# Post-mixer norm on the output projection: squares summed by ScalarE straight from PSUM, gain product by VectorE straight from PSUM

A Trainium2 kernel in raw Bass, reviewed for correctness before it was run.

## The reference

~~~python
import jax
import jax.numpy as jnp
from jax import lax
import numpy as np
D_MODEL = 1024
BATCH = 1
SEQ = 256
DEPTH = 2
CTX_LEN = 256
GRID_W = 64
EPS = 1e-6
MLA_HEADS = 4
MLA_Q_RANK = 256
MLA_KV_RANK = 128
MLA_NOPE = 64
MLA_ROPE = 32
MLA_V = 64
ROPE_BASE = 10000.0
Q_BLOCK = 128
NA_HEADS = 4
NA_DIM = 64
NA_KR = 8
NA_KC = 16
ML_HEADS = 4
ML_QK = 64
ML_V = 128
ML_CHUNK = 128
N_EXPERTS = 16
D_EXPERT = 1024
EC_FACTOR = 2
MLA_W = MLA_HEADS * MLA_V
NA_W = NA_HEADS * NA_DIM
ML_W = ML_HEADS * ML_V
IN_SIZES = (MLA_Q_RANK, MLA_KV_RANK, MLA_ROPE,
            NA_W, NA_W, NA_W,
            ML_HEADS * ML_QK, ML_HEADS * ML_QK, ML_W, ML_W, 4 * ML_HEADS,
            3 * D_MODEL)
D_IN = sum(IN_SIZES)
kernel_name = 'hybrid_mla_natten_mlstm_ecmoe_diffusion'
def rmsnorm(x, g):
    xf = x.astype(jnp.float32)
    xf = xf * lax.rsqrt(jnp.mean(jnp.square(xf), axis=-1, keepdims=True) + EPS)
    return (xf * g.astype(jnp.float32)).astype(x.dtype)
def split_in(z):
    offs = np.cumsum(IN_SIZES)[:-1].tolist()
    return jnp.split(z, offs, axis=-1)
def rope_2d(n):
    t = jnp.arange(n)
    pos = jnp.stack([t // GRID_W, t % GRID_W], axis=-1).astype(jnp.float32)
    nf = MLA_ROPE // 4
    inv = ROPE_BASE ** (-jnp.arange(nf, dtype=jnp.float32) / nf)
    ang = pos[..., None] * inv
    return jnp.cos(ang), jnp.sin(ang)
def apply_rope_2d(x, cos, sin):
    xs = x.reshape(x.shape[:-1] + (2, 2, MLA_ROPE // 4))
    x1, x2 = xs[..., 0, :], xs[..., 1, :]
    cos, sin = cos.astype(x.dtype), sin.astype(x.dtype)
    out = jnp.stack([x1 * cos - x2 * sin, x1 * sin + x2 * cos], axis=-2)
    return out.reshape(x.shape)
def mla_queries(cq, g_q, w_uq, cos, sin):
    q = jnp.einsum('bnr,rhe->bnhe', rmsnorm(cq, g_q), w_uq)
    q_nope, q_rope = q[..., :MLA_NOPE], q[..., MLA_NOPE:]
    if cos is not None:
        q_rope = apply_rope_2d(q_rope, cos[:, None], sin[:, None])
    return jnp.concatenate([q_nope, q_rope], axis=-1)
def mla_keys_values(ckv, kr, g_kv, w_ukv, cos, sin):
    kv = jnp.einsum('bnr,rhe->bnhe', rmsnorm(ckv, g_kv), w_ukv)
    k_nope, v = kv[..., :MLA_NOPE], kv[..., MLA_NOPE:]
    if cos is not None:
        kr = apply_rope_2d(kr, cos, sin)
    k_rope = jnp.broadcast_to(kr[:, :, None, :], k_nope.shape[:3] + (MLA_ROPE,))
    return jnp.concatenate([k_nope, k_rope], axis=-1), v
def block_attention(q, k, v):
    B, n, H, E = q.shape
    scale = E ** -0.5
    qb = jnp.moveaxis(q.reshape(B, n // Q_BLOCK, Q_BLOCK, H, E), 1, 0)
    def one_block(q_blk):
        s = jnp.einsum('bqhe,bkhe->bhqk', q_blk, k).astype(jnp.float32) * scale
        p = jax.nn.softmax(s, axis=-1).astype(v.dtype)
        return jnp.einsum('bhqk,bkhv->bqhv', p, v)
    o = lax.map(one_block, qb)
    return jnp.moveaxis(o, 0, 1).reshape(B, n, H, v.shape[-1])
def neighbourhood_attention(q, k, v, k_ctx, v_ctx, rpb):
    B, n, H, d = q.shape
    rows = n // GRID_W
    kr = min(NA_KR, rows)
    scale = d ** -0.5
    grid = lambda t: t.reshape(B, rows, GRID_W, H, d)
    qg, kg, vg = grid(q), grid(k), grid(v)
    cols = jnp.arange(GRID_W)
    col_idx = jnp.clip(cols - NA_KC // 2, 0, GRID_W - NA_KC)[:, None] + jnp.arange(NA_KC)[None, :]
    dc = col_idx - cols[:, None]
    n_loc = kr * NA_KC
    def one_row(r):
        rs = jnp.clip(r - kr // 2, 0, rows - kr)
        q_r = lax.dynamic_index_in_dim(qg, r, axis=1, keepdims=False)
        k_win = lax.dynamic_slice_in_dim(kg, rs, kr, axis=1)[:, :, col_idx]
        v_win = lax.dynamic_slice_in_dim(vg, rs, kr, axis=1)[:, :, col_idx]
        dr = rs + jnp.arange(kr) - r
        bias = rpb[:, dr[:, None, None] + NA_KR - 1, dc[None] + NA_KC - 1]
        bias = jnp.transpose(bias, (0, 2, 1, 3)).reshape(H, GRID_W, n_loc).astype(jnp.float32)
        s_loc = jnp.einsum('bwhd,biwjhd->bhwij', q_r, k_win).reshape(B, H, GRID_W, n_loc)
        s_ctx = jnp.einsum('bwhd,bchd->bhwc', q_r, k_ctx)
        s = jnp.concatenate([s_loc.astype(jnp.float32) * scale + bias,
                             s_ctx.astype(jnp.float32) * scale], axis=-1)
        p = jax.nn.softmax(s, axis=-1).astype(v.dtype)
        p_loc = p[..., :n_loc].reshape(B, H, GRID_W, kr, NA_KC)
        return (jnp.einsum('bhwij,biwjhd->bwhd', p_loc, v_win)
                + jnp.einsum('bhwc,bchd->bwhd', p[..., n_loc:], v_ctx))
    o = lax.map(one_row, jnp.arange(rows))
    return jnp.moveaxis(o, 0, 1).reshape(B, n, H, d)
def mlstm_scan(q, k, v, i_pre, f_pre, state, with_out):
    B, H, n, _ = q.shape
    nc = n // ML_CHUNK
    chunks = lambda t: jnp.moveaxis(t.reshape((B, H, nc, ML_CHUNK) + t.shape[3:]), 2, 0)
    tri = jnp.tril(jnp.ones((ML_CHUNK, ML_CHUNK), dtype=bool))
    def step(carry, inp):
        C, nv, m = carry
        qc, kc, vc, ic, fc = inp
        b = jnp.cumsum(jax.nn.log_sigmoid(fc), axis=-1)
        bL = b[..., -1]
        w_log = bL[..., None] - b + ic
        m_new = jnp.maximum(bL + m, jnp.max(w_log, axis=-1))
        decay = jnp.exp(bL + m - m_new)
        w = jnp.exp(w_log - m_new[..., None])
        C_new = decay[..., None, None] * C + jnp.einsum('bhs,bhsv,bhsk->bhvk', w, vc, kc)
        n_new = decay[..., None] * nv + jnp.einsum('bhs,bhsk->bhk', w, kc)
        new = (C_new, n_new, m_new)
        if not with_out:
            return new, None
        d_log = jnp.where(tri, b[..., :, None] - b[..., None, :] + ic[..., None, :], -jnp.inf)
        inter = b + m[..., None]
        m_t = jnp.maximum(inter, jnp.max(d_log, axis=-1))
        a = jnp.exp(inter - m_t)
        s = jnp.einsum('bhtk,bhsk->bhts', qc, kc) * jnp.exp(d_log - m_t[..., None])
        num = a[..., None] * jnp.einsum('bhvk,bhtk->bhtv', C, qc) + jnp.einsum('bhts,bhsv->bhtv', s, vc)
        den = a * jnp.einsum('bhk,bhtk->bht', nv, qc) + jnp.sum(s, axis=-1)
        h = num / jnp.maximum(jnp.abs(den), jnp.exp(-m_t))[..., None]
        return new, h
    state, hs = lax.scan(step, state, (chunks(q), chunks(k), chunks(v), chunks(i_pre), chunks(f_pre)))
    if not with_out:
        return state, None
    return state, jnp.moveaxis(hs, 0, 2).reshape(B, H, n, ML_V)
def mlstm_bidir(mq, mk, mv, mg, mq_c, mk_c, mv_c, mg_c, b_ml, ctx_out):
    def prep(q, k, v, g):
        B, n, _ = q.shape
        th = lambda t, dd: jnp.transpose(t.reshape(B, n, ML_HEADS, dd), (0, 2, 1, 3)).astype(jnp.float32)
        gates = jnp.transpose((g + b_ml).astype(jnp.float32).reshape(B, n, 4, ML_HEADS), (2, 0, 3, 1))
        return th(q, ML_QK), th(k, ML_QK) * (ML_QK ** -0.5), th(v, ML_V), gates
    q, k, v, g = prep(mq, mk, mv, mg)
    qc, kc, vc, gc = prep(mq_c, mk_c, mv_c, mg_c)
    B = q.shape[0]
    zero = (jnp.zeros((B, ML_HEADS, ML_V, ML_QK), jnp.float32),
            jnp.zeros((B, ML_HEADS, ML_QK), jnp.float32),
            jnp.zeros((B, ML_HEADS), jnp.float32))
    fl = lambda t: jnp.flip(t, axis=2)
    s_f, hc_f = mlstm_scan(qc, kc, vc, gc[0], gc[1], zero, ctx_out)
    _, h_f = mlstm_scan(q, k, v, g[0], g[1], s_f, True)
    s_b, hc_b = mlstm_scan(fl(qc), fl(kc), fl(vc), fl(gc[2]), fl(gc[3]), zero, ctx_out)
    _, h_b = mlstm_scan(fl(q), fl(k), fl(v), fl(g[2]), fl(g[3]), s_b, True)
    h = jnp.transpose(h_f + fl(h_b), (0, 2, 1, 3))
    if not ctx_out:
        return h, None
    return h, jnp.transpose(hc_f + fl(hc_b), (0, 2, 1, 3))
def mlstm_output(h, o, g_ml):
    hn = rmsnorm(h, g_ml.reshape(ML_HEADS, ML_V)).reshape(o.shape[:2] + (ML_W,))
    return hn.astype(o.dtype) * jax.nn.sigmoid(o)
def merge(a, b, m, gates, w_br_mla, w_br_na, w_br_ml, w_out):
    g_a, g_b, g_m = jnp.split(jax.nn.sigmoid(gates), 3, axis=-1)
    flat = lambda t: t.reshape(t.shape[:2] + (-1,))
    y = g_a * (flat(a) @ w_br_mla) + g_b * (flat(b) @ w_br_na) + g_m * (m @ w_br_ml)
    return y @ w_out
def token_mixers(h, hc, w_in, g_q, g_kv, w_uq, w_ukv, rpb, b_ml, g_ml,
                 w_br_mla, w_br_na, w_br_ml, w_out, ctx_out):
    n = h.shape[1]
    (cq, ckv, kr, nq, nk, nv, mq, mk, mv, mo, mg, bg) = split_in(h @ w_in)
    (cq_c, ckv_c, kr_c, nq_c, nk_c, nv_c, mq_c, mk_c, mv_c, mo_c, mg_c, bg_c) = split_in(hc @ w_in)
    cos, sin = rope_2d(n)
    k_c, v_c = mla_keys_values(ckv_c, kr_c, g_kv, w_ukv, None, None)
    k_l, v_l = mla_keys_values(ckv, kr, g_kv, w_ukv, cos, sin)
    a = block_attention(mla_queries(cq, g_q, w_uq, cos, sin),
                        jnp.concatenate([k_c, k_l], axis=1), jnp.concatenate([v_c, v_l], axis=1))
    nh = lambda t: t.reshape(t.shape[:2] + (NA_HEADS, NA_DIM))
    b = neighbourhood_attention(nh(nq), nh(nk), nh(nv), nh(nk_c), nh(nv_c), rpb)
    m, m_c = mlstm_bidir(mq, mk, mv, mg, mq_c, mk_c, mv_c, mg_c, b_ml, ctx_out)
    y = merge(a, b, mlstm_output(m, mo, g_ml), bg, w_br_mla, w_br_na, w_br_ml, w_out)
    if not ctx_out:
        return y, None
    a_c = block_attention(mla_queries(cq_c, g_q, w_uq, None, None), k_c, v_c)
    b_c = block_attention(nh(nq_c), nh(nk_c), nh(nv_c))
    y_c = merge(a_c, b_c, mlstm_output(m_c, mo_c, g_ml), bg_c, w_br_mla, w_br_na, w_br_ml, w_out)
    return y, y_c
def expert_choice_ffn(h, w_router, w1, w3, w2):
    B, n, _ = h.shape
    cap = EC_FACTOR * n // N_EXPERTS
    aff = jax.nn.softmax((h @ w_router).astype(jnp.float32), axis=-1)
    g, idx = lax.top_k(jnp.swapaxes(aff, 1, 2), cap)
    bidx = jnp.arange(B)[:, None, None]
    xs = h[bidx, idx]
    hid = jax.nn.silu(jnp.einsum('becd,edf->becf', xs, w1)) * jnp.einsum('becd,edf->becf', xs, w3)
    y = jnp.einsum('becf,efd->becd', hid, w2) * g[..., None].astype(h.dtype)
    return jnp.zeros_like(h).at[bidx, idx].add(y)
def setup_inputs(seed: int = 0) -> dict:
    key = jax.random.key(seed)
    ks = iter(jax.random.split(key, 32))
    nrm = lambda shape, scale: jax.random.normal(next(ks), shape, jnp.float32) * scale
    L, D = DEPTH, D_MODEL
    f_bias = jnp.linspace(3.0, 6.0, ML_HEADS)
    gate_base = jnp.concatenate([jnp.zeros(ML_HEADS), f_bias, jnp.zeros(ML_HEADS), f_bias])
    return {
        'x': nrm((BATCH, SEQ, D), 1.0),
        'c': nrm((BATCH, D), 1.0),
        'ctx': nrm((BATCH, CTX_LEN, D), 1.0),
        'c_ctx': nrm((D,), 1.0),
        'w_mod': nrm((L, D, 6 * D), 0.5 * D ** -0.5),
        'b_mod': nrm((L, 6 * D), 0.02),
        'g_pre1': 1.0 + nrm((L, D), 0.02),
        'g_post1': 1.0 + nrm((L, D), 0.02),
        'g_pre2': 1.0 + nrm((L, D), 0.02),
        'g_post2': 1.0 + nrm((L, D), 0.02),
        'w_in': nrm((L, D, D_IN), D ** -0.5),
        'g_q': 1.0 + nrm((L, MLA_Q_RANK), 0.02),
        'g_kv': 1.0 + nrm((L, MLA_KV_RANK), 0.02),
        'w_uq': nrm((L, MLA_Q_RANK, MLA_HEADS, MLA_NOPE + MLA_ROPE), MLA_Q_RANK ** -0.5),
        'w_ukv': nrm((L, MLA_KV_RANK, MLA_HEADS, MLA_NOPE + MLA_V), MLA_KV_RANK ** -0.5),
        'rpb': nrm((L, NA_HEADS, 2 * NA_KR - 1, 2 * NA_KC - 1), 0.1),
        'b_ml_gates': gate_base + nrm((L, 4 * ML_HEADS), 0.1),
        'g_ml': 1.0 + nrm((L, ML_W), 0.02),
        'w_br_mla': nrm((L, MLA_W, D), MLA_W ** -0.5),
        'w_br_na': nrm((L, NA_W, D), NA_W ** -0.5),
        'w_br_ml': nrm((L, ML_W, D), ML_W ** -0.5),
        'w_out': nrm((L, D, D), D ** -0.5),
        'w_router': nrm((L, D, N_EXPERTS), D ** -0.5),
        'w_e1': nrm((L, N_EXPERTS, D, D_EXPERT), D ** -0.5),
        'w_e3': nrm((L, N_EXPERTS, D, D_EXPERT), D ** -0.5),
        'w_e2': nrm((L, N_EXPERTS, D_EXPERT, D), D_EXPERT ** -0.5),
    }
def reference(x, c, ctx, c_ctx, w_mod, b_mod, g_pre1, g_post1, g_pre2, g_post2, w_in, g_q, g_kv,
              w_uq, w_ukv, rpb, b_ml_gates, g_ml, w_br_mla, w_br_na, w_br_ml, w_out,
              w_router, w_e1, w_e3, w_e2):
    xc = ctx
    for l in range(DEPTH):
        ctx_out = l < DEPTH - 1
        mod = jax.nn.silu(c) @ w_mod[l] + b_mod[l]
        mod_c = jax.nn.silu(c_ctx) @ w_mod[l] + b_mod[l]
        sh1, sc1, gt1, sh2, sc2, gt2 = jnp.split(mod[:, None, :], 6, axis=-1)
        shc1, scc1, gtc1, shc2, scc2, gtc2 = jnp.split(mod_c, 6, axis=-1)
        h = rmsnorm(x, g_pre1[l]) * (1.0 + sc1) + sh1
        hc = rmsnorm(xc, g_pre1[l]) * (1.0 + scc1) + shc1
        y, y_c = token_mixers(h, hc, w_in[l], g_q[l], g_kv[l], w_uq[l], w_ukv[l], rpb[l],
                              b_ml_gates[l], g_ml[l], w_br_mla[l], w_br_na[l], w_br_ml[l],
                              w_out[l], ctx_out)
        x = x + gt1 * rmsnorm(y, g_post1[l])
        h2 = rmsnorm(x, g_pre2[l]) * (1.0 + sc2) + sh2
        x = x + gt2 * rmsnorm(expert_choice_ffn(h2, w_router[l], w_e1[l], w_e3[l], w_e2[l]), g_post2[l])
        if ctx_out:
            xc = xc + gtc1 * rmsnorm(y_c, g_post1[l])
            hc2 = rmsnorm(xc, g_pre2[l]) * (1.0 + scc2) + shc2
            xc = xc + gtc2 * rmsnorm(expert_choice_ffn(hc2, w_router[l], w_e1[l], w_e3[l], w_e2[l]), g_post2[l])
    return x
_drawn_inputs = setup_inputs
def setup_inputs(seed=0):
    import zlib
    import numpy as np
    out = dict(_drawn_inputs(seed))
    spreads = {}
    factors = {'g_post2': 3.091, 'g_q': 7.716, 'g_kv': 2.715, 'rpb': 5.281}
    for name, (base, spread) in spreads.items():
        noise = np.random.default_rng([zlib.crc32(name.encode()), seed]).standard_normal(out[name].shape)
        drawn = base * np.exp(spread * noise) if base else spread * noise
        out[name] = jnp.asarray(drawn.astype(out[name].dtype))
    for name, factor in factors.items():
        out[name] = (out[name] * factor).astype(out[name].dtype)
    return out
~~~

## The kernel before

This version passed the check below.

Parts that the change does not touch are left out, as marked.

~~~python
from contextlib import ExitStack
import numpy as np
import concourse.bass as bass
from concourse import mybir
F32 = mybir.dt.float32
ALU = mybir.AluOpType
ACT = mybir.ActivationFunctionType
AX = mybir.AxisListType
P = 128
D = 1024
KD = D // P
CTX = 256
SEQ = 256
T = CTX + SEQ
EPS = 1e-6
NEG = -1e30
GRID_W = 64
HEADS = 4
Q_RANK = 256
NOPE = 64
ROPE = 32
QK = NOPE + ROPE
NA_KR, NA_KC = 8, 16
RPB_R, RPB_C = 2 * NA_KR - 1, 2 * NA_KC - 1
ML_V = 128
N_EXP = 16
CAP = 32
GROUP = P // CAP
SLOTS = 8
SLOT = 2048
BLK = SLOT // KD
C_CQ, C_CKV, C_NQ, C_NK, C_NV = 0, 256, 416, 672, 928
C_MQ, C_MK, C_MV, C_MO, C_MG, C_BG = 1184, 1440, 1696, 2208, 2720, 2736
MOD_GROUPS = [(l, g) for l in range(2) for g in range(3)]
def rope_table():
    t = np.arange(SEQ)
    pos = np.stack([t // GRID_W, t % GRID_W], 0).astype(np.float32)
    nf = ROPE // 4
    inv = (np.float32(10000.0) ** (-np.arange(nf, dtype=np.float32) / np.float32(nf))).astype(np.float32)
    ang = (pos[:, None, :] * inv[None, :, None]).astype(np.float32)
    cos = np.repeat(np.cos(ang)[:, None], 2, 1).reshape(ROPE, SEQ)
    sin = np.stack([-np.sin(ang), np.sin(ang)], 1).reshape(ROPE, SEQ)
    return np.stack([cos, sin], 1).astype(np.float32)
class Layer:
    def __init__(self, n):
        self.n = n
        self.streams = [0, 1] if n == 0 else [1]
        self.chunks = [2 * s + c for s in self.streams for c in range(2)]
        self.t0 = self.chunks[0] * P
        self.tq = slice(self.t0, T)
        self.nt = len(self.chunks)
        self.ns = len(self.streams)
        self.units = [(kind, 2 * hp + i, t) for kind in ("mla", "na") for hp in range(HEADS // 2) for t in self.chunks
                      for i in range(2)]
        self.pairs = [(h, d) for h in range(HEADS) for d in range(2)]
        self.M = CAP * self.ns
        self.NT = P // self.M
        self.NW = D // self.NT
UNITS0, PAIRS0 = 32, 8
LAYER0 = dict(
    params_mg=16, params=64, wgp_ready=1, wuqr_ready=1, v_ones=1, rel_loaded=16 * 2 * HEADS, rel_mm=1, rel_turned=1, rel_ready=1,
    n1_rstd=4, n1_xn=4, n1_tr=KD, n1_lat=KD, n1_ctx=KD, n2_rstd=4, router_scaled=1, shift_ready=1, xt_lo=4, xt_hi=4, xt_act=4, xt_dve=4,
    abs_f=1, log1p=1, rows_ready=1, rows_tr=1, cols_ready=1, sc_ready=HEADS, nm_ready=PAIRS0, e1_ready=4 * PAIRS0,
    exp_done=4 * PAIRS0, p_ready=PAIRS0, num_ready=2 * PAIRS0, num_used=2 * PAIRS0, head_rstd=1, hn_ready=1,
    hm_tr=HEADS, mlstm_out=HEADS, hm_taken=HEADS, lowrank_ready=1, roped=1,
    attn_score=UNITS0, attn_max=UNITS0, attn_exp=UNITS0, attn_p=UNITS0, attn_tr=UNITS0, attn_pt=UNITS0,
    attn_v=UNITS0 // 2, attn_o=UNITS0 // 2, mg_gate=18, mg_sig=24, mg_branch=24, mg_used=24, merged=KD,
    wo_ready=16, wo_taken=16, g1_ready=4, g1_taken=4, g2_ready=4, g2_taken=4, post1_rstd=4, post2_rstd=4,
    x_post1=4, x_post2=4, logit_parts=4, lgT_ready=4, logits=4, logits_used=4, lg_shift=1, lg_exp=1, aff_ready=1, affT_tr=1, rank_ready=1, rank_tr=1,
    hot_ready=16, rows_scaled=16, weighted=4, gathered=16, gt_tr=4, gt_ready=4, xs_lat=8, xs_ctx=8, silu=N_EXP,
    hid_ready=N_EXP, hid_tr=N_EXP, hidT_ready=N_EXP, y_taken=N_EXP,
    scattered=32, ya_added=33,
)
def before(name, l):
    return LAYER0[name] * l
SUMMED = {2: 6, 3: 15}
FIRST_SUMMED = [(0, 1), (2,), (3,), (4, 5), (6, 7), (), ()]
def mods_summed(l, u):
    return [(o, u - first) for o, first in SUMMED.items() if l == 0 and first <= u < first + KD]
def weight_loads(layer):
    loads = [("mod", *MOD_GROUPS[5 if layer else 0], k) for k in range(KD)]
    for c, ks in zip((C_MQ, C_MK, C_MV, C_MV + BLK, C_NQ, C_NK, C_NV), FIRST_SUMMED):
        loads.append(("in", layer, c, BLK))
        if layer == 0:
            loads += [("mod", *MOD_GROUPS[1], k) for k in ks]
    loads += [("in", layer, C_CKV, C_NQ - C_CKV)]
    loads += [("in", layer, c, BLK) for c in (C_CQ, C_MO, C_MO + BLK)]
    loads += [("in", layer, C_BG + m * D, BLK) for m in range(3)]
    loads += [("branch", layer, jp) for jp in range(2)]
    for jp in range(KD // 2):
        for m in range(3):
            if jp:
                loads += [("in", layer, C_BG + m * D + jp * BLK, BLK)]
            step = 3 * jp + m
            for u in (2 * step - 1, 2 * step):
                loads += [("mod", *MOD_GROUPS[o], k) for o, k in mods_summed(layer, u)]
        if 1 <= jp < KD // 2 - 1:
            loads += [("branch", layer, jp + 1)]
    loads += [("out", layer, nb) for nb in range(D // BLK)]
    return loads
def ring_loads(layer):
    return [w for w in weight_loads(layer) if w[0] != "branch"]
PROJECTIONS = ["gate_parts", "mq0", "gate_rows", "mq1", "mk0", "mk1", *(f"mv{h}{t}" for h in range(2) for t in range(4)),
# ... lines 104 to 106 left out
PROJECTION_BANK, BANK_USED_BY = [], []
# ... lines 108 to 121 left out
def pj_index(l, name):
    return l * len(PROJECTIONS) + PROJECTIONS.index(name)
GROUPS = N_EXP // GROUP
EXPERT_LOADS = []
# ... lines 126 to 130 left out
BASE = []
# ... lines 132 to 135 left out
SPARE = [{2: "mix0", 5: "mix1", 8: "mix2", 11: "mix3", 14: "yg", 17: "xst1", 20: "ya0", 23: "ya1"},
         {2: "ctx_rows", 5: "mixer_consts", 8: "old_rows", 11: "ya0", 14: "mix0", 17: "yg", 20: "mix1", 23: "mix2",
          26: "mix3", 29: "merged_end", 32: "ya1", 35: "gains"}]
SPARE_ORDER = [[2, 5, 8, 11, 20], [23, 14, 17], [2, 5, 8, 11], [14, 20, 23, 26], [29, 32, 17, 35]]
SLOT_OF, PREVIOUS, USE = [], [], []
# ... lines 141 to 168 left out
def backbone(nc, x, c, ctx, c_ctx, w_mod, b_mod, g_pre1, g_post1, g_pre2, g_post2, w_in, g_q, g_kv, w_uq, w_ukv,
             rpb, b_ml_gates, g_ml, w_br_mla, w_br_na, w_br_ml, w_out, w_router, w_e1, w_e3, w_e2, rope, out):
    with ExitStack() as stack:
        def sb(name, *shape):
            return stack.enter_context(nc.sbuf_tensor(name, [P, *shape], F32))
        sems = {}
        def sem(name):
            if name not in sems:
                sems[name] = stack.enter_context(nc.semaphore(name))
            return sems[name]
        layers = [Layer(0), Layer(1)]
        X = sb("X", 4, D)
# ... lines 181 to 209 left out
        ARENA = 23568
# ... lines 211 to 232 left out
        E = [view(14352 + 2048 * b, 4, T) for b in range(2)]
# ... lines 234 to 254 left out
        BT = view(8192, HEADS, 6, GRID_W)
        Pa = [view(14352 + 512 * b, T) for b in range(2)]
        PT = [view(15376 + 512 * b, T) for b in range(2)]
# ... lines 258 to 282 left out
        GT = view(22400, 2, SEQ)
# ... lines 284 to 290 left out
        ps = stack.enter_context(nc.psum_tensor("ps", [P, 8, 512], F32))
        COL_C, COL_GQ, COL_GKV, COL_GML = 0, 16, 20, 22
# ... lines 293 to 309 left out
        def _(sp):
# ... lines 311 to 318 left out
            def spare_free(l, name):
# ... lines 320 to 330 left out
                elif name == "ya0":
                    if l:
                        sp.wait_ge(sem("merged"), before("merged", l) + KD)
                    else:
                        sp.wait_ge(sem("x_post1"), 2)
                elif name in ("ya1", "gains"):
                    sp.wait_ge(sem("x_post1"), before("x_post1", l) + layers[l].nt)
                elif name == "yg":
                    sp.wait_ge(sem("n2_rstd"), before("n2_rstd", l) + layers[l].nt)
# ... lines 340 to 342 left out
                else:
                    sp.wait_ge(sem("wo_ready"), before("wo_ready", l) + 4 * layers[l].nt)
            def load(n, dst, src):
                if isinstance(SLOT_OF[n], str):
# ... lines 347 to 575 left out
        def _(pe):
# ... lines 577 to 654 left out
            def project(l, name, o, pairs, release=False):
# ... lines 656 to 666 left out
                slot_done[0] += release
            def blk(w, n=BLK):
                return w[:, 0:KD * n].rearrange("p (k n) -> p k n", k=KD)
            def feature_major(l, name, w, j, tok, release):
# ... lines 671 to 675 left out
            for l, L in enumerate(layers):
# ... lines 677 to 946 left out
                def spread_gate(which):
                    row = gate_row(l, which)
                    for si, s in enumerate(L.streams):
                        for half in range(2):
                            g = si * 2 + half
                            if which == 1 and g >= 2:
                                pe.wait_ge(sem("g1_taken"), before("g1_taken", l) + g - 1)
                            r = 32 * ((2 if which == 2 else 0) + half) + s
                            pe.matmul(ps[:, gate_bank(which, g), :], ident[:, r:r + 1].to_broadcast([P, P]), row,
# ... lines 956 to 959 left out
                for t in L.chunks:
                    for nb in range(D // BLK):
                        if o >= 6:
                            pe.wait_ge(sem("wo_taken"), before("wo_taken", l) + o - 5)
                        for k in range(KD):
                            mm = pe.matmul(ps[:, o % 6, 0:BLK], merged[:, k, t * P:(t + 1) * P], wo[nb][:, k, :],
                                           start=k == 0, stop=k == KD - 1)
                            if k == 0 and t == L.chunks[-1] and nb:
                                mm.then_inc(used, 1)
                        mm.then_inc(sem("wo_ready"), 1)
                        o += 1
                    if t == L.chunks[0]:
# ... lines 972 to 974 left out
                        spread_gate(1)
                pe.wait_ge(sem("wo_ready"), before("wo_ready", l) + o)
                pe.nop().then_inc(used, 1)
                pe.wait_ge(sem("router_scaled"), l + 1)
                pe.wait_ge(sem("g1_taken"), before("g1_taken", l) + 2 * L.ns)
                for si, s in enumerate(L.streams):
                    mm = pe.matmul(ps[:, 6, si * P:(si + 1) * P], ones[:, :], wsh[:, s, :, :].rearrange("p k e -> p (k e)"),
                                   start=True, stop=True)
                mm.then_inc(sem("shift_ready"), 1)
                pe.wait_ge(sem("wo_taken"), before("wo_taken", l) + o)
                def turn_rows(j):
                    t, b = L.chunks[j], 4 * (j % 2)
                    pe.wait_ge(sem("x_post1"), before("x_post1", l) + j + 1)
                    if j >= 2:
                        pe.wait_ge(sem("xt_act"), before("xt_act", l) + j - 1)
# ... lines 990 to 1025 left out
                R = N_EXP * L.ns
# ... lines 1027 to 1035 left out
                M, NT, NW = L.M, L.NT, L.NW
# ... lines 1037 to 1051 left out
                def turn_gates(g):
                    pe.wait_ge(sem("weighted"), before("weighted", l) + g + 1)
                    if g == GROUPS - 1:
                        pe.wait_ge(sem("g2_taken"), before("g2_taken", l) + 2 * L.ns)
                    last = 2 * min(g + 2, GROUPS)
                    pe.wait_ge(sem("xs_lat"), before("xs_lat", l) + last)
# ... lines 1058 to 1146 left out
        def _(act):
            done = [0]
            def own(ins):
                done[0] += 1
                ins.then_inc(sem("act_own"), 1)
                act.wait_ge(sem("act_own"), done[0])
            def copy(o, i):
                return act.activation(o, i, ACT.Copy)
            def rstd(o, i, n):
                own(act.activation(o, i, ACT.Ln, bias=eps_t[:, 0:1], scale=1.0 / n))
                return act.activation(o, o, ACT.Exp, scale=-0.5)
            def exp_ln():
                act.preload_act_table_set("natural_log_exp_and_others")
            def mod_cols(o):
                l, g = MOD_GROUPS[o]
                act.wait_ge(sem("mod_tr"), o + 1)
                src = ps[:, 7, :].rearrange("p (b j r) -> p b j r", b=4, r=32)[:, :, :, 0:2]
                copy(modT[:, l, g, :, :, :], src).then_inc(sem("mod_col"), 1)
            def norm_stat(which, t, junk):
                own(act.activation(junk, X[:, t, :], ACT.Square, accum_out=stat[:, t:t + 1]))
                rstd(stat[:, t:t + 1], stat[:, t:t + 1], D).then_inc(sem(f"n{which}_rstd"), 1)
            def norm_ctx(l, which, dst):
                n = f"n{which}"
# ... lines 1170 to 1194 left out
            for l, L in enumerate(layers):
# ... lines 1196 to 1202 left out
                if l == 0:
                    for k in range(KD):
                        act.wait_ge(sem("n1_tr"), k + 1)
                        copy(hT[:, k, 0:CTX], ps[:, k % 2, 0:CTX]).then_inc(sem("raw_ctx"), 1)
                    mod_cols(0)
                    act.wait_ge(sem("mod_col"), 1)
# ... lines 1209 to 1255 left out
                for t in L.chunks:
                    for h in range(HEADS):
                        ins = act.activation(E[0][:, t, 0:ML_V], hml[:, t, h, :], ACT.Square,
                                             accum_out=stat[:, 16 + 4 * t + h:17 + 4 * t + h])
                        own(ins)
                a = stat[:, 16 + 4 * L.chunks[0]:32]
                rstd(a, a, ML_V).then_inc(sem("head_rstd"), 1)
                b = bank(l, "ckv")
                copy(ckv, b)
                took(act.activation(sq[:, 2, :], b, ACT.Square))
                took_plain(kr_parts, bank(l, "kr_parts"))
                for c2 in range(2):
                    b = bank(l, f"cq{c2}")
                    copy(cq[:, c2, tq], b[:, tq])
                    took(act.activation(sq[:, c2, tq], b[:, tq], ACT.Square))
                b = bank(l, "kr")
                copy(kT[64:96, :, 0:CTX], b[64:96, 0:CTX].rearrange("p (a t) -> p a t", a=1).to_broadcast([32, HEADS, CTX]))
                copy(kr_a, b[64:96, CTX:T])
                took(copy(kr_b, b[96:128, 0:SEQ]))
                for j, (name, n_) in ((1, ("ckv_sum", P)), (0, ("cq_sum", Q_RANK))):
                    b = bank(l, name)
                    cols = tq if j == 0 else slice(0, T)
                    own(act.activation(rs2[j][:, cols], b[:, cols], ACT.Ln, bias=eps_t[:, 0:1], scale=1.0 / n_))
                    took(act.activation(rs2[j][:, cols], rs2[j][:, cols], ACT.Exp, scale=-0.5))
                for h in range(2):
                    took_plain(sgo[:, h, tq], bank(l, f"mo{h}")[:, tq], ACT.Sigmoid)
# ... lines 1282 to 1287 left out
                for hp in range(HEADS // 2):
                    b = bank(l, f"k{hp}")
                    copy(kT[0:64, 2 * hp, :], b[0:64, :])
                    took_plain(kT[0:64, 2 * hp + 1, :], b[64:128, :])
                for t in range(4):
# ... lines 1293 to 1297 left out
                def pt_copy(i):
                    n_ = T if L.units[i][2] >= 2 else CTX
                    act.wait_ge(sem("attn_tr"), before("attn_tr", l) + i + 1)
                    if i >= 2:
                        act.wait_ge(sem("attn_v"), before("attn_v", l) + i // 2)
                    copy(PT[i % 2][:, 0:n_], ps[:, 2 + i % 2, 0:n_]).then_inc(sem("attn_pt"), 1)
                nu = len(L.units)
                for i in range(nu + 1):
                    if i < nu:
                        n_ = T if L.units[i][2] >= 2 else CTX
                        act.wait_ge(sem("attn_max"), before("attn_max", l) + i + 1)
                        if i >= 2:
                            act.wait_ge(sem("attn_tr"), before("attn_tr", l) + i - 1)
                        act.activation(Pa[i % 2][:, 0:n_], ps[:, i % 2, 0:n_], ACT.Exp, bias=stat[:, 32 + i % 2:33 + i % 2],
                                       accum_out=stat[:, 34 + i % 2:35 + i % 2]).then_inc(sem("attn_exp"), 1)
                    if i >= 1:
                        pt_copy(i - 1)
                    for f in range(6):
                        if i < nu and gate_step(f, nu) == i:
                            took_plain(early[f][:, tq], bank(l, f"gate{f}")[:, tq])
                act.wait_ge(sem("attn_o"), before("attn_o", l) + nu // 2)
                act.wait_ge(sem("proj_taken"), pj[0])
                for u in range(24):
                    if u >= 3:
                        act.wait_ge(sem("mg_used"), before("mg_used", l) + u - 2)
                    if u >= 6:
                        act.wait_ge(sem("mg_gate"), before("mg_gate", l) + u - 5)
                    src = early[u] if u < 6 else ps[:, u % 3, :]
                    act.activation(sg_m[u % 3][:, tq], src[:, tq], ACT.Sigmoid).then_inc(sem("mg_sig"), 1)
                    if l == 0 and u in (8, 17):
                        mod_cols(1 if u == 8 else 2)
                exp_ln()
                def gate_rows_taken(which, G):
                    for si, s in enumerate(L.streams):
                        for half in range(2):
                            act.wait_ge(sem(f"g{which}_ready"), before(f"g{which}_ready", l) + 2 * si + half + 1)
                            copy(G[:, s, 512 * half:512 * half + 512], ps[:, gate_bank(which, 2 * si + half), :]).then_inc(sem(f"g{which}_taken"), 1)
                def post_stat(which, t, Y, junk):
                    own(act.activation(junk, Y[:, t, :], ACT.Square, accum_out=stat[:, 40 + t:41 + t]))
                    rstd(stat[:, 40 + t:41 + t], stat[:, 40 + t:41 + t], D).then_inc(sem(f"post{which}_rstd"), 1)
                o = 0
                for j, t in enumerate(L.chunks):
                    for nb in range(4):
                        if j and nb == 3:
                            act.wait_ge(sem("x_post1"), before("x_post1", l) + j)
                            norm_stat(2, L.chunks[j - 1], junk_y)
                        act.wait_ge(sem("wo_ready"), before("wo_ready", l) + o + 1)
                        copy(Ym[:, t, nb * BLK:(nb + 1) * BLK], ps[:, o % 6, 0:BLK]).then_inc(sem("wo_taken"), 1)
                        o += 1
                    if j == 0:
                        if l == 0:
                            mod_cols(3)
                        gate_rows_taken(1, G1)
                    act.wait_ge(sem("wo_taken"), before("wo_taken", l) + o)
                    post_stat(1, t, Ym, junk_y)
                def rows_turned(j):
                    act.wait_ge(sem("xt_lo"), before("xt_lo", l) + j + 1)
                    copy(XTs[l][:, L.chunks[j], 0:4, :], ps[:, 4 * (j % 2), :].rearrange("p (k t) -> p k t", k=4))\
                        .then_inc(sem("xt_act"), 1)
                def parts_taken(j):
                    cols = slice(L.chunks[j] * P, (L.chunks[j] + 1) * P)
                    act.wait_ge(sem("logit_parts"), before("logit_parts", l) + j + 1)
                    copy(lgT[:, cols], ps[:, 2, cols]).then_inc(sem("lgT_ready"), 1)
                if nt == 4:
                    rows_turned(0)
                    rows_turned(1)
                    parts_taken(0)
                    parts_taken(1)
                    rows_turned(2)
                    parts_taken(2)
                else:
                    rows_turned(0)
                    parts_taken(0)
                tl = L.chunks[-1]
                act.wait_ge(sem("x_post1"), before("x_post1", l) + nt)
                own(act.activation(junk_y, X[:, tl, :], ACT.Square, accum_out=stat[:, tl:tl + 1]))
                rows_turned(nt - 1)
                rstd(stat[:, tl:tl + 1], stat[:, tl:tl + 1], D).then_inc(sem("n2_rstd"), 1)
                parts_taken(nt - 1)
                act.wait_ge(sem("lg_shift"), before("lg_shift", l) + 1)
                act.activation(lg[:, 0:2 * L.ns, :], lg[:, 0:2 * L.ns, :], ACT.Exp).then_inc(sem("lg_exp"), 1)
                act.preload_act_table(ACT.Silu)
                NW = L.NW
                def scale_rows(g):
                    for si, s in enumerate(L.streams):
                        for c2 in range(2):
                            n = 2 * L.ns * g + 2 * si + c2
                            act.wait_ge(sem("hot_ready"), before("hot_ready", l) + n + 1)
                            if g and si == 0 and c2 == 0:
                                act.wait_ge(sem("gathered"), before("gathered", l) + 2 * L.ns * g)
                            t = 2 * s + c2
                            act.activation(Srs[l][:, si, c2, :], hots[l][:, si, c2, :], ACT.Identity, scale=stat[:, t:t + 1])\
                                .then_inc(sem("rows_scaled"), 1)
                def gathered_ctx(g):
# ... lines 1392 to 1403 left out
                for e in range(N_EXP + 1):
# ... lines 1405 to 1409 left out
                    if e:
                        act.wait_ge(sem("hid_tr"), before("hid_tr", l) + e)
                        copy(hidTs[l][:, 0:NW], ps[:, 2, 0:NW]).then_inc(sem("hidT_ready"), 1)
                    g, at = divmod(e, GROUP)
                    if e == N_EXP - 2:
# ... lines 1415 to 1419 left out
                    if at == 3:
                        act.wait_ge(sem("gt_tr"), before("gt_tr", l) + g + 1)
                        copy(GT[:, 0:L.ns, :], ps[:, 4, 0:256 * L.ns].rearrange("p (s t) -> p s t", s=L.ns))\
                            .then_inc(sem("gt_ready"), 1)
                        if l == 0 and g == 0:
                            mod_cols(4)
                exp_ln()
                for j, t in enumerate(L.chunks):
                    act.wait_ge(sem("ya_added"), before("ya_added", l) + 4 * L.ns * (GROUPS - 1) + 2 * (j + 1) + 1)
                    post_stat(2, t, Ya, junk2)
        @block.vector
        def _(dve):
# ... lines 1432 to 1436 left out
            def mod_row(o):
# ... lines 1438 to 1443 left out
                dve.wait_ge(sem("mod_rows_ready"), o + 1)
                own(dve.tensor_tensor(dst, ps[:, 6, :], b_row[:, :], ALU.add))
                dve.scalar_tensor_tensor(out=dst, in0=dst, scalar=one_add[:, g:g + 1], in1=g_row[:, :],
                                         op0=ALU.add, op1=ALU.mult).then_inc(sem("mod_row"), 1)
            def mod_part(o, k):
                n = ring_loads(0).index(("mod", *MOD_GROUPS[o], k))
# ... lines 1450 to 1476 left out
            def norm_rows(l, which, j, t, dst):
# ... lines 1478 to 1480 left out
                if which == 2:
                    a, b = a.rearrange("p (q k i) -> p q k i", q=4, k=2), b.rearrange("p (q i k) -> p q k i", q=4, k=2)
                dve.tensor_scalar(a, b, stat[:, t:t + 1], None, ALU.mult).then_inc(sem(f"{n}_xn"), 1)
            def norm_lat(l, which, hdst):
                n = f"n{which}"
                sc, sh = ((SC1, SH1), (SC2, SH2))[which - 1]
                for k in range(KD):
                    dve.wait_ge(sem(f"{n}_tr"), before(f"{n}_tr", l) + k + 1)
                    dve.tensor_scalar(hdst[:, k, CTX:T], ps[:, 2 + k % 2, 0:SEQ], mod_col(l, sc, k, 1), mod_col(l, sh, k, 1),
                                      ALU.mult, ALU.add).then_inc(sem(f"{n}_lat"), 1)
            dve.wait_ge(sem("consts_ready"), 1)
            for l, L in enumerate(layers):
# ... lines 1493 to 1540 left out
                def exponents(u):
# ... lines 1542 to 1545 left out
                    for s in range(4):
# ... lines 1547 to 1549 left out
                        dve.scalar_tensor_tensor(out=E[u % 2][:, s, t0 * P:t1 * P], in0=ps[:, 3 + d, t0 * P:t1 * P],
                                                 scalar=gcol[:, s, r:r + 1], in1=mask[:, m:m + (t1 - t0) * P],
                                                 op0=ALU.add, op1=ALU.min).then_inc(sem("e1_ready"), 1)
                def weigh(u):
                    h, d = L.pairs[u]
# ... lines 1555 to 1607 left out
                def heads(a):
                    return a.rearrange("p (a t) -> p a t", a=1).to_broadcast([32, HEADS, SEQ])
                dve.tensor_tensor(kT[64:96, :, CTX:T], heads(kr_a), heads(kr_b), ALU.add)
                dve.wait_ge(sem("proj_taken"), pj_index(l, "cq_sum") + 1)
                for c2 in range(2):
# ... lines 1613 to 1634 left out
                own(dve.tensor_tensor(qrt[64:96, :, :], qrt[64:96, :, :], heads(sin), ALU.mult))
                dve.tensor_tensor(ql, ql, qrt[64:96, :, :], ALU.add).then_inc(sem("roped"), 1)
                gate_head(2)
                gate_head(3)
                def row_max(i):
# ... lines 1640 to 1642 left out
                    if kind == "na" and t >= 2:
                        d0 = 2 - 2 * (t - 2)
                        loc = ps[:, i % 2, CTX:T]
                        dve.wait_ge(sem("rel_ready"), before("rel_ready", l) + 1)
                        own(dve.tensor_tensor(loc, loc, BT[:, h, d0:d0 + 4, :].rearrange("p d c -> p (d c)"), ALU.add))
                    dve.tensor_reduce(stat[:, 32 + i % 2:33 + i % 2], ps[:, i % 2, 0:n_], AX.X, ALU.max, negate=True)\
                        .then_inc(sem("attn_max"), 1)
                def normalise(i):
                    n_ = T if L.units[i][2] >= 2 else CTX
                    dve.wait_ge(sem("attn_exp"), before("attn_exp", l) + i + 1)
                    own(dve.reciprocal(stat[:, 36 + i % 2:37 + i % 2], stat[:, 34 + i % 2:35 + i % 2]))
                    dve.tensor_scalar(Pa[i % 2][:, 0:n_], Pa[i % 2][:, 0:n_], stat[:, 36 + i % 2:37 + i % 2], None, ALU.mult)\
                        .then_inc(sem("attn_p"), 1)
                def head(i):
# ... lines 1657 to 1667 left out
                        head(i - 4)
                for u in range(24):
                    jp, m, half = u // 6, (u // 2) % 3, u % 2
                    dst = merged[:, 2 * jp + half, tq]
                    dve.wait_ge(sem("mg_sig"), before("mg_sig", l) + u + 1)
                    dve.wait_ge(sem("mg_branch"), before("mg_branch", l) + u + 1)
                    if m == 0:
                        dve.tensor_tensor(dst, sg_m[u % 3][:, tq], ps[:, 3 + u % 3, tq], ALU.mult).then_inc(sem("mg_used"), 1)
                    else:
                        dve.tensor_tensor(tmp_m[:, tq], sg_m[u % 3][:, tq], ps[:, 3 + u % 3, tq], ALU.mult)\
                            .then_inc(sem("mg_used"), 1)
                        dve.wait_ge(sem("mg_used"), before("mg_used", l) + u + 1)
                        ins = dve.tensor_tensor(dst, dst, tmp_m[:, tq], ALU.add)
                        if m == 2:
                            ins.then_inc(sem("merged"), 1)
                            dve.wait_ge(sem("merged"), before("merged", l) + 2 * jp + half + 1)
                        else:
                            own(ins)
                    if l == 0 and u == 15:
                        mod_row(2)
                    for o, k in mods_summed(l, u):
                        mod_part(o, k)
                if l == 0:
                    mod_row(3)
                def post(which, j, t, Y, G, tmp):
                    s = t // 2
                    if t % 2 == 0:
                        dve.wait_ge(sem(f"g{which}_taken"), before(f"g{which}_taken", l) + 2 * L.streams.index(s) + 2)
                    dve.wait_ge(sem(f"post{which}_rstd"), before(f"post{which}_rstd", l) + j + 1)
                    own(dve.scalar_tensor_tensor(out=tmp, in0=Y[:, t, :], scalar=stat[:, 40 + t:41 + t], in1=G[:, s, :],
                                                 op0=ALU.mult, op1=ALU.mult))
                    dve.tensor_tensor(X[:, t, :], X[:, t, :], tmp, ALU.add).then_inc(sem(f"x_post{which}"), 1)
                    dve.wait_ge(sem(f"x_post{which}"), before(f"x_post{which}", l) + j + 1)
                ns = L.ns
                R = N_EXP * ns
                lgs, af = lg[:, 0:2 * ns, :], aff[:, 0:2 * ns, :]
                def rows_turned(j):
                    dve.wait_ge(sem("xt_hi"), before("xt_hi", l) + j + 1)
                    dve.tensor_copy(XTs[l][:, L.chunks[j], 4:KD, :], ps[:, 4 * (j % 2) + 1, :].rearrange("p (k t) -> p k t", k=4))\
                        .then_inc(sem("xt_dve"), 1)
                def logits_of(j):
                    t = L.chunks[j]
                    si = L.streams.index(t // 2)
                    a = t % 2 * ns + si
                    dve.wait_ge(sem("logits"), before("logits", l) + j + 1)
                    dve.wait_ge(sem("n2_rstd"), before("n2_rstd", l) + j + 1)
                    dve.scalar_tensor_tensor(out=lg[:, a, :], in0=ps[:, 3 + 4 * (j % 2), a * N_EXP:(a + 1) * N_EXP],
                                             scalar=stat[:, t:t + 1], in1=shl[:, si, :],
                                             op0=ALU.mult, op1=ALU.add).then_inc(sem("logits_used"), 1)
                for j, t in enumerate(L.chunks[:-1]):
                    if l == 0:
                        for k in ((0, 1, 2, 3), (4, 5), (6, 7))[j]:
                            mod4_part(k)
                    post(1, j, t, Ym, G1, tmp1)
                for j in range(nt // 2):
                    rows_turned(j)
                post(1, nt - 1, L.chunks[-1], Ym, G1, tmp1)
                dve.wait_ge(sem("shift_ready"), l + 1)
                own(dve.tensor_reduce(shl[:, 0:ns, :], ps[:, 6, 0:P * ns].rearrange("p (s k e) -> p s e k", s=ns, k=KD),
                                      AX.X, ALU.add))
                for j in range(nt // 2, nt - 1):
                    rows_turned(j)
                for j in range(nt - 1):
                    logits_of(j)
                rows_turned(nt - 1)
                logits_of(nt - 1)
                dve.wait_ge(sem("logits_used"), before("logits_used", l) + nt)
                def per_token(at):
                    return stat[:, at:at + 2 * ns].rearrange("p (a e) -> p a e", e=1).to_broadcast([P, 2 * ns, N_EXP])
                own(dve.tensor_reduce(stat[:, 52:52 + 2 * ns], lgs, AX.X, ALU.max, negate=True))
                dve.tensor_tensor(lgs, lgs, per_token(52), ALU.add).then_inc(sem("lg_shift"), 1)
                dve.wait_ge(sem("lg_exp"), before("lg_exp", l) + 1)
                own(dve.tensor_reduce(stat[:, 56:56 + 2 * ns], lgs, AX.X, ALU.add))
                own(dve.reciprocal(stat[:, 60:60 + 2 * ns], stat[:, 56:56 + 2 * ns]))
                dve.tensor_tensor(af, lgs, per_token(60), ALU.mult).then_inc(sem("aff_ready"), 1)
                if l == 0:
                    dve.wait_ge(sem("mod_summed"), 4)
                dve.wait_ge(sem("affT_tr"), before("affT_tr", l) + 1)
                own(dve.tensor_copy(wk[0][0:R, :], ps[0:R, 2, 0:SEQ]))
                for r in range(CAP // 8):
                    own(dve.max(top8[0:R, :], wk[r % 2][0:R, :]))
                    own(dve.match_replace(wk[(r + 1) % 2][0:R, :], top8[0:R, :], wk[r % 2][0:R, :], -1.0))
                own(dve.tensor_scalar(msk[0:R, :], wk[0][0:R, :], 0.0, None, ALU.is_lt))
                own(dve.tensor_tensor_scan(out=affT[0:R, :], data0=ones[0:R, 0:1].to_broadcast([R, SEQ]), data1=msk[0:R, :],
                                           initial=0.0, op0=ALU.mult, op1=ALU.add))
                own(dve.tensor_tensor(csum[0:R, :], affT[0:R, :], msk[0:R, :], ALU.mult))
                dve.tensor_scalar(csum[0:R, :], csum[0:R, :], -1.0, None, ALU.add).then_inc(sem("rank_ready"), 1)
                dve.wait_ge(sem("rank_tr"), before("rank_tr", l) + 1)
                own(dve.tensor_copy(pmT[:, :, 0:R], ps[:, 3, 0:64].rearrange("p (c r) -> p c r", c=2)[:, :, 0:R]))
                io = iota[:, :].rearrange("p (a j) -> p a j", a=1).to_broadcast([P, GROUP, CAP])
# ... lines 1758 to 1770 left out
                NW, NB_ = L.NW, 4 * ns
                def gathered_lat(g):
                    for k in range(KD):
# ... lines 1774 to 1776 left out
                        ins = dve.tensor_scalar(XSTs[l][g % 2][:, k, :, (ns - 1) * CAP:ns * CAP],
                                                ps[:, 6 + b, i * P:(i + 1) * P].rearrange("p (e j) -> p e j", e=GROUP),
                                                mod_col(l, SC2, k, 1), mod_col(l, SH2, k, 1), ALU.mult, ALU.add)
                        if i == 3:
                            ins.then_inc(sem("xs_lat"), 1)
                def scatter_add(g):
                    for o in range(NB_):
                        si, c2, half = o // 4, (o // 2) % 2, o % 2
                        y = Ya[:, 2 * L.streams[si] + c2, half * 512:(half + 1) * 512]
                        dve.wait_ge(sem("scattered"), before("scattered", l) + g * NB_ + (o + 1))
                        dve.tensor_tensor(y, y, ps[:, 4 + o % 4, :], ALU.add).then_inc(sem("ya_added"), 1)
                gathered_lat(0)
                for e in range(N_EXP + 1):
# ... lines 1790 to 1811 left out
                for j, t in enumerate(L.chunks):
                    post(2, j, t, Ya, G2s[l], tmp2s[l])
                if l == 0:
                    dve.wait_ge(sem("x_post2"), 4)
def mod_loaded(o):
    l = 1 if o == 5 else 0
    return BASE[l] + ring_loads(l).index(("mod", *MOD_GROUPS[o], KD - 1)) + 1
def gate_step(f, nu):
    return next(i for i in range(nu) if (f + 1) * KD <= 6 * KD * (i + 1) // nu)
# ... lines 1821 to 1843 left out
_INS = ['x', 'c', 'ctx', 'c_ctx', 'w_mod', 'b_mod', 'g_pre1', 'g_post1', 'g_pre2', 'g_post2', 'w_in', 'g_q', 'g_kv',
        'w_uq', 'w_ukv', 'rpb', 'b_ml_gates', 'g_ml', 'w_br_mla', 'w_br_na', 'w_br_ml', 'w_out',
        'w_router', 'w_e1', 'w_e3', 'w_e2']
def kernel(**inputs):
# ... lines 1848 to 1853 left out
    for name in _INS:
        a = _np.ascontiguousarray(inputs[name])
        arrays[f"in_{name}_dram"] = a
        args.append(nc.dram_tensor(f"in_{name}_dram", a.shape, _mybir.dt.from_np(a.dtype), kind="ExternalInput").ap())
    a = rope_table()
    arrays["rope_dram"] = a
    args.append(nc.dram_tensor("rope_dram", a.shape, _mybir.dt.from_np(a.dtype), kind="ExternalInput").ap())
    args.append(nc.dram_tensor("out_0_dram", (1, SEQ, D), _mybir.dt.from_np(_np.dtype("float32")), kind="ExternalOutput").ap())
# ... lines 1862 to 1865 left out
~~~

## The change

The output projection's blocks were copied from PSUM to `Ym` by ScalarE, then squared in a second full-width pass. Now ScalarE squares each block directly in PSUM with `accum_out`, and VectorE multiplies the same block by the gate row `G1` into `Ym`, which frees the bank. VectorE adds the four partial sums, ScalarE turns the total into the reciprocal root, and one fused multiply-add updates `X`. This removes a ScalarE pass per token chunk.

~~~diff
--- before.py
+++ after.py
@@ -64,9 +64,9 @@
     exp_done=4 * PAIRS0, p_ready=PAIRS0, num_ready=2 * PAIRS0, num_used=2 * PAIRS0, head_rstd=1, hn_ready=1,
     hm_tr=HEADS, mlstm_out=HEADS, hm_taken=HEADS, lowrank_ready=1, roped=1,
     attn_score=UNITS0, attn_max=UNITS0, attn_exp=UNITS0, attn_p=UNITS0, attn_tr=UNITS0, attn_pt=UNITS0,
     attn_v=UNITS0 // 2, attn_o=UNITS0 // 2, mg_gate=18, mg_sig=24, mg_branch=24, mg_used=24, merged=KD,
-    wo_ready=16, wo_taken=16, g1_ready=4, g1_taken=4, g2_ready=4, g2_taken=4, post1_rstd=4, post2_rstd=4,
+    wo_ready=16, wo_squared=16, wo_taken=16, post1_summed=4, g1_ready=4, g1_taken=4, g2_ready=4, g2_taken=4, post1_rstd=4, post2_rstd=4,
     x_post1=4, x_post2=4, logit_parts=4, lgT_ready=4, logits=4, logits_used=4, lg_shift=1, lg_exp=1, aff_ready=1, affT_tr=1, rank_ready=1, rank_tr=1,
     hot_ready=16, rows_scaled=16, weighted=4, gathered=16, gt_tr=4, gt_ready=4, xs_lat=8, xs_ctx=8, silu=N_EXP,
     hid_ready=N_EXP, hid_tr=N_EXP, hidT_ready=N_EXP, y_taken=N_EXP,
     scattered=32, ya_added=33,
@@ -1341,16 +1341,18 @@
                         if j and nb == 3:
                             act.wait_ge(sem("x_post1"), before("x_post1", l) + j)
                             norm_stat(2, L.chunks[j - 1], junk_y)
                         act.wait_ge(sem("wo_ready"), before("wo_ready", l) + o + 1)
-                        copy(Ym[:, t, nb * BLK:(nb + 1) * BLK], ps[:, o % 6, 0:BLK]).then_inc(sem("wo_taken"), 1)
+                        at = 16 + 4 * t + nb
+                        act.activation(junk_y[:, 0:BLK], ps[:, o % 6, 0:BLK], ACT.Square, accum_out=stat[:, at:at + 1])\
+                            .then_inc(sem("wo_squared"), 1)
                         o += 1
                     if j == 0:
                         if l == 0:
                             mod_cols(3)
                         gate_rows_taken(1, G1)
-                    act.wait_ge(sem("wo_taken"), before("wo_taken", l) + o)
-                    post_stat(1, t, Ym, junk_y)
+                    act.wait_ge(sem("post1_summed"), before("post1_summed", l) + j + 1)
+                    rstd(stat[:, 40 + t:41 + t], stat[:, 40 + t:41 + t], D).then_inc(sem("post1_rstd"), 1)
                 def rows_turned(j):
                     act.wait_ge(sem("xt_lo"), before("xt_lo", l) + j + 1)
                     copy(XTs[l][:, L.chunks[j], 0:4, :], ps[:, 4 * (j % 2), :].rearrange("p (k t) -> p k t", k=4))\
                         .then_inc(sem("xt_act"), 1)
@@ -1697,8 +1699,25 @@
                     own(dve.scalar_tensor_tensor(out=tmp, in0=Y[:, t, :], scalar=stat[:, 40 + t:41 + t], in1=G[:, s, :],
                                                  op0=ALU.mult, op1=ALU.mult))
                     dve.tensor_tensor(X[:, t, :], X[:, t, :], tmp, ALU.add).then_inc(sem(f"x_post{which}"), 1)
                     dve.wait_ge(sem(f"x_post{which}"), before(f"x_post{which}", l) + j + 1)
+                def post1(j, t):
+                    s = t // 2
+                    if t % 2 == 0:
+                        dve.wait_ge(sem("g1_taken"), before("g1_taken", l) + 2 * L.streams.index(s) + 2)
+                    for nb in range(4):
+                        o = 4 * j + nb
+                        cols = slice(nb * BLK, (nb + 1) * BLK)
+                        dve.wait_ge(sem("wo_squared"), before("wo_squared", l) + o + 1)
+                        if nb == 3:
+                            dve.tensor_reduce(stat[:, 40 + t:41 + t], stat[:, 16 + 4 * t:20 + 4 * t], AX.X, ALU.add)\
+                                .then_inc(sem("post1_summed"), 1)
+                        dve.tensor_tensor(Ym[:, t, cols], ps[:, o % 6, 0:BLK], G1[:, s, cols], ALU.mult).then_inc(sem("wo_taken"), 1)
+                    dve.wait_ge(sem("wo_taken"), before("wo_taken", l) + 4 * (j + 1))
+                    dve.wait_ge(sem("post1_rstd"), before("post1_rstd", l) + j + 1)
+                    dve.scalar_tensor_tensor(out=X[:, t, :], in0=Ym[:, t, :], scalar=stat[:, 40 + t:41 + t], in1=X[:, t, :],
+                                             op0=ALU.mult, op1=ALU.add).then_inc(sem("x_post1"), 1)
+                    dve.wait_ge(sem("x_post1"), before("x_post1", l) + j + 1)
                 ns = L.ns
                 R = N_EXP * ns
                 lgs, af = lg[:, 0:2 * ns, :], aff[:, 0:2 * ns, :]
                 def rows_turned(j):
@@ -1717,12 +1736,12 @@
                 for j, t in enumerate(L.chunks[:-1]):
                     if l == 0:
                         for k in ((0, 1, 2, 3), (4, 5), (6, 7))[j]:
                             mod4_part(k)
-                    post(1, j, t, Ym, G1, tmp1)
+                    post1(j, t)
                 for j in range(nt // 2):
                     rows_turned(j)
-                post(1, nt - 1, L.chunks[-1], Ym, G1, tmp1)
+                post1(nt - 1, L.chunks[-1])
                 dve.wait_ge(sem("shift_ready"), l + 1)
                 own(dve.tensor_reduce(shl[:, 0:ns, :], ps[:, 6, 0:P * ns].rearrange("p (s k e) -> p s e k", s=ns, k=KD),
                                       AX.X, ALU.add))
                 for j in range(nt // 2, nt - 1):
~~~

## The check

The check is the build for the chip, then a run in the instruction-level simulator with its race detector on. The run must end, and the outputs must be finite and agree with the reference within bounds. The ways it can end:

A. it passes
B. a data race: two accesses to the same memory (SBUF, PSUM or DRAM) that nothing orders, a PSUM bank conflict among them
C. a semaphore race: a wait that different increments can meet, or an increment or clear that is not ordered with a wait and can change what the wait sees
D. deadlock or hang: instructions wait on each other for ever, whether the build finds the cycle, the simulator stops, or the run times out
E. NaN or inf turns up in an output or on the way
F. wrong values: finite, but they differ from the reference by more than the check allows
G. a read of memory that was never written or still holds another tile's data, or an access out of bounds
H. the build refuses the kernel: no space, an operand or instruction that the hardware rules do not allow, or a check of the builder such as low-precision accumulation
I. the chip stops the program with an error

## The review, before the run

**Release of the wo banks (`wo_taken`), least trusted.**
- The increment moves from ScalarE's copy to VectorE's multiply in `post1`. Every waiter on it now depends on VectorE's program order.
- Inside PE's loop, `o >= 6` waits for `o - 5`. The largest need is 10 at o = 15, which `post1(2)` supplies.
- After the loop PE runs `pe.wait_ge(sem("wo_taken"), before("wo_taken", l) + o)` with o = 16 in layer 0. Only after that wait is `turn_rows` defined, so every call to it comes later.
- VectorE's order is `post1(0)`, `post1(1)`, `post1(2)`, then `for j in range(nt // 2): rows_turned(j)`, and only then `post1(nt - 1, L.chunks[-1])`.
- `rows_turned(0)` waits for `xt_hi >= 1`, which comes from PE's transposes in `turn_rows(0)`.
- At that point `wo_taken` is 12. The last four increments belong to `post1(3)`, which is behind `rows_turned(0)`.
- So PE waits for 16 at 12, and VectorE waits for `xt_hi` 1 at 0. ScalarE squares block 15 and then waits for `post1_summed` 4 at 3. None can move.
- In the old version ScalarE raised `wo_taken` without needing `post(1, 3)`, so the same VectorE order was legal.
- Layer 1 has the same shape: PE wants 8, while `post1(0)` gives 4 before `rows_turned(0)`.

**mod4 parts.** `mod4_part(4)` to `mod4_part(7)` now precede increments that PE needs in its last chunk. If their loads wait for an out-weight slot, that is a second cycle. The slot table is not shown, so this stays open.

**`junk_y`.** Successive squares all write `junk_y[:, 0:BLK]` on ScalarE. No `own` separates the first three of a chunk, and neither does a wait that covers the previous square. The `wo_ready` wait reaches back only about six blocks. The older loop over `E[0][:, t, 0:ML_V]` uses `own(ins)` for each head. If the detector objects to unordered same-engine overwrites, it would speak at the second block, before the hang. In-order overwrites of junk that nobody reads are harmless in value. This is the main alternative.

**PSUM sharing.** ScalarE and VectorE both read bank `o % 6`. The Trainium skill's PSUM page counts simultaneous reads of one bank and quadrant by two engines as a collision. Here `dve.wait_ge(sem("wo_squared"), ... + o + 1)` orders the pair. ScalarE's next square is in another bank. PE's reuse waits for VectorE, which itself waited for ScalarE, so that is safe.

**Gate rows.** `post1(0)` waits for `g1_taken` 2 before taking any block. PE issues the gate spread after four blocks, with no `wo_taken` wait yet, and ScalarE reaches `gate_rows_taken` without VectorE's blocks. Chunk 2 needs 4, and all four come in chunk 0. There is no cycle here.

**Statistics.** Columns `16 + 4t + nb` run from 16 to 31. The mLSTM head statistics held there are consumed earlier. The reduce comes after the fourth `wo_squared`, and `post1_summed` orders it before `rstd`. Both uses of column `40 + t` are ordered.

**`Ym` and `X`.** The wait for `wo_taken` at `4 * (j + 1)` orders the four multiplies before the fused update. `post1_rstd` orders the scalar. The `x_post1` wait still protects ScalarE's norm and the spare-region loads.

**Counters.** `wo_squared=16` and `post1_summed=4` match layer 0's trips and give correct bases for layer 1.

**Numerics and operands.** `y * G1 * rstd + X` is the reference formula in another order. Each VectorE op has at most one PSUM tensor input. Shapes are 256 columns on all sides.

The fault is a wait cycle at the end of layer 0's output projection. No hidden line can break it unless `xt_hi` has a producer other than `turn_rows`.

Chances: A 2, B 27, C 1, D 67, E 0, F 1, G 1, H 1, I 0.

Forecast: D.

## The result

The version failed with a data race.

~~~text
RaceCondition: Single-core race (core 0)
WRITE(arena) without proper synchronization with prior op WRITE(arena) which is Activation instruction #243, but this WRITE is only synchronized with Activation instructions through #242.
Prior Instruction I-8092 : ACT Activation wait:S[wo_ready]>=1 out=[dt.float32@arena_set+12288:[[23568, 128], [1, 256]], dt.float32@stat_set+16:[[64, 128], [1, 1]]] in=[dt.float32@ps_set:[[4096, 128], [1, 256]], 0, 1, 0] func=ActivationFunctionType.Square  update:S[wo_squared]++1
Current Instruction I-8094 : ACT Activation wait:S[wo_ready]>=2 out=[dt.float32@arena_set+12288:[[23568, 128], [1, 256]], dt.float32@stat_set+17:[[64, 128], [1, 1]]] in=[dt.float32@ps_set+512:[[4096, 128], [1, 256]], 0, 1, 0] func=ActivationFunctionType.Square  update:S[wo_squared]++1
~~~

## The repair

A later version passed the same check. Against the failing version:

~~~diff
--- before.py
+++ after.py
@@ -1337,19 +1337,19 @@
                     rstd(stat[:, 40 + t:41 + t], stat[:, 40 + t:41 + t], D).then_inc(sem(f"post{which}_rstd"), 1)
                 o = 0
                 for j, t in enumerate(L.chunks):
                     for nb in range(4):
                         if j and nb == 3:
                             act.wait_ge(sem("x_post1"), before("x_post1", l) + j)
                             norm_stat(2, L.chunks[j - 1], junk_y)
                         act.wait_ge(sem("wo_ready"), before("wo_ready", l) + o + 1)
                         at = 16 + 4 * t + nb
-                        act.activation(junk_y[:, 0:BLK], ps[:, o % 6, 0:BLK], ACT.Square, accum_out=stat[:, at:at + 1])\
+                        act.activation(Ym[:, t, nb * BLK:(nb + 1) * BLK], ps[:, o % 6, 0:BLK], ACT.Square, accum_out=stat[:, at:at + 1])\
                             .then_inc(sem("wo_squared"), 1)
                         o += 1
                     if j == 0:
                         if l == 0:
                             mod_cols(3)
                         gate_rows_taken(1, G1)
                     act.wait_ge(sem("post1_summed"), before("post1_summed", l) + j + 1)
                     rstd(stat[:, 40 + t:41 + t], stat[:, 40 + t:41 + t], D).then_inc(sem("post1_rstd"), 1)
                 def rows_turned(j):
@@ -1732,21 +1732,21 @@
                     dve.wait_ge(sem("n2_rstd"), before("n2_rstd", l) + j + 1)
                     dve.scalar_tensor_tensor(out=lg[:, a, :], in0=ps[:, 3 + 4 * (j % 2), a * N_EXP:(a + 1) * N_EXP],
                                              scalar=stat[:, t:t + 1], in1=shl[:, si, :],
                                              op0=ALU.mult, op1=ALU.add).then_inc(sem("logits_used"), 1)
                 for j, t in enumerate(L.chunks[:-1]):
                     if l == 0:
                         for k in ((0, 1, 2, 3), (4, 5), (6, 7))[j]:
                             mod4_part(k)
                     post1(j, t)
+                post1(nt - 1, L.chunks[-1])
                 for j in range(nt // 2):
                     rows_turned(j)
-                post1(nt - 1, L.chunks[-1])
                 dve.wait_ge(sem("shift_ready"), l + 1)
                 own(dve.tensor_reduce(shl[:, 0:ns, :], ps[:, 6, 0:P * ns].rearrange("p (s k e) -> p s e k", s=ns, k=KD),
                                       AX.X, ALU.add))
                 for j in range(nt // 2, nt - 1):
                     rows_turned(j)
                 for j in range(nt - 1):
                     logits_of(j)
                 rows_turned(nt - 1)
                 logits_of(nt - 1)
~~~

## Which parts matter

Each of these was run through the same check:

- only the part of the repair at lines 1346 to 1346 (from `act.activation(junk_y[:, 0:BLK], ps[:, o % 6, 0:BLK], ACT.Square, accu`) of the failing version: deadlocked ("DeadlockException: Deadlock detected! / simulate(): machine quiescent with 22 timeline(s) still parked — deadlock: /   core 0 I-1275: parked on SemWait { wait: SyncWait { sync_type: semaphore, id: 126, ant_name: Some("logit_parts"), wait_mode: sem_ge_imm, wait_value: Some(4), wait_reg: None }, receive_overhead_ns: 8 }")
- only the part of the repair at lines 1741 to 1743 (from `for j in range(nt // 2):`) of the failing version: failed with a data race, as before

## Why

The race lies in the new square:

`act.activation(junk_y[:, 0:BLK], ps[:, o % 6, 0:BLK], ACT.Square, accum_out=stat[:, at:at + 1])`

Each of the four blocks of every chunk writes its elementwise result to the same 256 columns of `junk_y`.

The tool's two instructions can be counted out. The waits `wo_ready>=1` and `wo_ready>=2` are `before("wo_ready", 0) + o + 1` for o = 0 and o = 1. The outputs `stat_set+16` and `stat_set+17` are `16 + 4 * t + nb` for t = 0 with nb = 0 and 1. They are therefore the first two blocks of chunk 0 in layer 0. Both write `arena_set+12288`, length 256.

Nothing makes the second square wait for the first to finish. The first increments `wo_squared`, but in the printed code only VectorE waits on that. The second waits for `wo_ready`, which PE raises. PE needs `wo_taken` only from o = 6, so for block 1 that wait says nothing about an earlier square. The detector reports exactly this: the write is synchronized through activation #242, and the prior write is #243.

The old version did not have the overlap. Its copies wrote disjoint columns of `Ym`, and `post_stat` wrapped its junk-writing square in `own`, which waits for completion.

The first hunk of the repair sends the square's output to `Ym[:, t, nb * BLK:(nb + 1) * BLK]`. Squares of different blocks now write disjoint bytes. VectorE overwrites those bytes with the gain product only after `dve.wait_ge(sem("wo_squared"), before("wo_squared", l) + o + 1)`. This removes the unordered overlap and does not merely hide it. The other hunk alone leaves the same race, as its run shows.

The second hunk cures a separate fault that the race hid. With only the first hunk, the run deadlocked. In code order, PE issues all 16 blocks of layer 0 and then waits for `wo_taken` at `before("wo_taken", l) + o`, which is 16. `turn_rows` is defined below that wait, so its transposes come later still. VectorE runs `post1` for chunks 0 to 2, raising `wo_taken` to 12. It then enters `rows_turned(0)`, which waits for `xt_hi` at 1, and `post1(nt - 1, L.chunks[-1])` stands after that loop. PE waits for the last four increments, which lie behind VectorE's wait, and VectorE waits for a transpose that lies behind PE's wait. Before the change ScalarE raised `wo_taken`, so VectorE's order did no harm. Moving the last `post1` ahead of the loop breaks the cycle.

The deadlock message prints only one of 22 parked timelines, a wait for `logit_parts` at 4, and names no engine. By the printed code ScalarE would stop earlier, at `post1_summed`, so that line is probably a downstream waiter elsewhere. The cycle itself is read from the code. The runs confirm that there is a deadlock and that, with the first hunk in place, reordering `post1` removes it. The `mod4_part` calls stay ahead of `post1` in the passing version, so they do not deadlock it.

Wrapping each square in `own` would probably satisfy the detector as well, but an instruction there already updates `wo_squared`, so this needs care (not run).

## On a chip

The overlapping writes would probably not change a value: in the printed lines nothing reads `junk_y`, each sum goes to its own `stat` column, and the Trainium skill's PSUM page calls ScalarE's queue strict FIFO. The wait cycle behind the race would hang a chip, since it follows from semaphore counts in the code; no chip run is shown.

## The review in hindsight

The review named the actual cause and even the trip: "it would speak at the second block, before the hang". It chose D all the same, with 27 for B. The step that went wrong is the condition "If the detector objects to unordered same-engine overwrites", followed by "In-order overwrites of junk that nobody reads are harmless in value". Harmlessness in value is no argument about a race detector, and the review had already found that no wait covered the previous square.

The code hinted at the answer. The head-statistics loop overwrites `E[0][:, t, 0:ML_V]` and calls `own(ins)` each time, and `norm_stat` and `post_stat` both put their junk squares under `own`. Those waits order ScalarE against itself. With the race at o = 1 and the hang only after o = 15, B had to come first.

The wait cycle was worked out correctly, with the right numbers, and is supported by the run of the first hunk alone. The open question on `mod4_part` is closed by the passing version, which keeps that order.

## What to carry to other kernels

When a pass is split into several smaller ones, check whether their scratch output still goes to one place, and whether something makes each write wait for the one before. The race detector reports unordered overwrites within ScalarE even if nobody reads the bytes. When a semaphore's increment moves to another engine, recount every waiter against that engine's program order, since an order that was legal before can close a cycle. If two faults are found, rank them by which one is reached first.
